# Finer-grained TensorE work in the kernel's two-group tail: gate-row products and final-norm statistic each split into two scheduled steps

A Trainium2 kernel in Tile, reviewed for correctness before it was run.

## The reference

~~~python
import jax, jax.numpy as jnp
from jax import lax
import numpy as np
D_MODEL = 1024
BATCH = 1
SEQ = 512
DEPTH = 1
DEC_BATCH = 8
DEC_SEQ = 16
PAST_LEN = 512
CHUNK = 64
Q_BLOCK = 128
N_HEADS = D_MODEL // 128
QK_NOPE = 64
QK_ROPE = 32
V_DIM = 64
KV_LORA = D_MODEL // 4
Q_LORA = 3 * KV_LORA
CONV_CH = D_MODEL // 2
CONV_W = 31
D_FF = 4 * D_MODEL
PLE_DIM = 256
ROPE_THETA = 10000.0
RMS_EPS = 1e-6
LN_EPS = 1e-5
SM_SCALE = (QK_NOPE + QK_ROPE) ** -0.5
NEG_INF = -1e30
OFF_KV = Q_LORA
OFF_KR = OFF_KV + KV_LORA
OFF_CONV = OFF_KR + QK_ROPE
OFF_GATE = OFF_CONV + 2 * CONV_CH
IN_W = OFF_GATE + 2 * D_MODEL
kernel_name = 'mla_conformer_parallel_stream_encoder_step'
def rmsnorm(x, g):
    xf = x.astype(jnp.float32)
    y = xf * lax.rsqrt(jnp.mean(xf * xf, axis=-1, keepdims=True) + RMS_EPS)
    return (y * g.astype(jnp.float32)).astype(x.dtype)
def layernorm(x, g, b):
    xf = x.astype(jnp.float32)
    mu = jnp.mean(xf, axis=-1, keepdims=True)
    xc = xf - mu
    y = xc * lax.rsqrt(jnp.mean(xc * xc, axis=-1, keepdims=True) + LN_EPS)
    return (y * g.astype(jnp.float32) + b.astype(jnp.float32)).astype(x.dtype)
def rope(x, pos):
    half = x.shape[-1] // 2
    inv = ROPE_THETA ** (-jnp.arange(half, dtype=jnp.float32) / half)
    ang = pos.astype(jnp.float32)[:, None] * inv[None, :]
    cos = jnp.cos(ang)[:, None, :]
    sin = jnp.sin(ang)[:, None, :]
    x1 = x[..., :half].astype(jnp.float32)
    x2 = x[..., half:].astype(jnp.float32)
    out = jnp.concatenate([x1 * cos - x2 * sin, x2 * cos + x1 * sin], axis=-1)
    return out.astype(x.dtype)
def attend(q_lat, q_rope, lat, kr, q_pos, k_pos):
    s = (jnp.einsum('bqhc,bkc->bhqk', q_lat, lat)
         + jnp.einsum('bqhr,bkr->bhqk', q_rope, kr)).astype(jnp.float32) * SM_SCALE
    mask = (k_pos // CHUNK)[None, :] <= (q_pos // CHUNK)[:, None]
    s = jnp.where(mask, s, NEG_INF)
    p = jax.nn.softmax(s, axis=-1).astype(lat.dtype)
    return jnp.einsum('bhqk,bkc->bqhc', p, lat)
def blocked_attend(q_lat, q_rope, lat, kr, q_pos, k_pos):
    B, T, H, C = q_lat.shape
    if T <= Q_BLOCK or T % Q_BLOCK != 0:
        return attend(q_lat, q_rope, lat, kr, q_pos, k_pos)
    nb = T // Q_BLOCK
    ql = q_lat.reshape(B, nb, Q_BLOCK, H, C).transpose(1, 0, 2, 3, 4)
    qr = q_rope.reshape(B, nb, Q_BLOCK, H, QK_ROPE).transpose(1, 0, 2, 3, 4)
    qp = q_pos.reshape(nb, Q_BLOCK)
    out = lax.map(lambda a: attend(a[0], a[1], lat, kr, a[2], k_pos), (ql, qr, qp))
    return out.transpose(1, 0, 2, 3, 4).reshape(B, T, H, C)
def encoder_layer(x, p_emb, q_pos, cache_lat, cache_kr, cache_cv,
                  norm_mix_g, w_in, q_norm_g, w_uq, kv_norm_g, w_uk, w_uv, w_attn_out,
                  conv_w, conv_b, conv_ln_g, conv_ln_b, w_conv_out, w_out,
                  norm_ffn_g, w_ff_up, w_ff_down, ple_norm_g, w_ple_gate, w_ple_proj):
    B, T, _ = x.shape
    h = rmsnorm(x, norm_mix_g)
    z = h @ w_in
    c_q = z[..., :OFF_KV]
    c_kv = z[..., OFF_KV:OFF_KR]
    k_r = z[..., OFF_KR:OFF_CONV]
    u2 = z[..., OFF_CONV:OFF_GATE]
    g = z[..., OFF_GATE:]
    q = jnp.einsum('bsc,chd->bshd', rmsnorm(c_q, q_norm_g), w_uq)
    q_nope = q[..., :QK_NOPE]
    q_rope = rope(q[..., QK_NOPE:], q_pos)
    q_lat = jnp.einsum('bshd,chd->bshc', q_nope, w_uk)
    latent = rmsnorm(c_kv, kv_norm_g)
    k_rope = rope(k_r[:, :, None, :], q_pos)[:, :, 0, :]
    if cache_lat is None:
        lat_all, kr_all, k_pos = latent, k_rope, q_pos
        u_hist = jnp.zeros((B, CONV_W - 1, CONV_CH), x.dtype)
    else:
        lat_all = jnp.concatenate([cache_lat, latent], axis=1)
        kr_all = jnp.concatenate([cache_kr, k_rope], axis=1)
        k_pos = jnp.arange(cache_lat.shape[1] + T)
        u_hist = cache_cv
    o_lat = blocked_attend(q_lat, q_rope, lat_all, kr_all, q_pos, k_pos)
    o = jnp.einsum('bshc,chd->bshd', o_lat, w_uv).reshape(B, T, N_HEADS * V_DIM)
    attn_branch = o @ w_attn_out
    u = u2[..., :CONV_CH] * jax.nn.sigmoid(u2[..., CONV_CH:])
    u_ext = jnp.concatenate([u_hist, u], axis=1)
    dw = lax.conv_general_dilated(u_ext, conv_w[:, None, :], (1,), 'VALID',
                                  dimension_numbers=('NWC', 'WIO', 'NWC'),
                                  feature_group_count=CONV_CH) + conv_b
    conv_branch = jax.nn.silu(layernorm(dw, conv_ln_g, conv_ln_b)) @ w_conv_out
    gate_a = jax.nn.sigmoid(g[..., :D_MODEL])
    gate_c = jax.nn.sigmoid(g[..., D_MODEL:])
    x = x + (gate_a * attn_branch + gate_c * conv_branch) @ w_out
    x = x + jnp.square(jax.nn.relu(rmsnorm(x, norm_ffn_g) @ w_ff_up)) @ w_ff_down
    x = x + jax.nn.sigmoid(rmsnorm(x, ple_norm_g) @ w_ple_gate) * (p_emb @ w_ple_proj)
    return x, latent, k_rope, u_ext[:, -(CONV_W - 1):]
def setup_inputs(seed: int = 0) -> dict:
    key = jax.random.key(seed)
    ks = jax.random.split(key, 32)
    f32 = jnp.float32
    L = DEPTH
    def nrm(k, shape, scale):
        return jax.random.normal(k, shape, f32) * scale
    def gain(k, n):
        return 1.0 + 0.1 * jax.random.normal(k, (L, n), f32)
    return {
        'x_prompt': nrm(ks[0], (BATCH, SEQ, D_MODEL), 1.0),
        'x_sample': nrm(ks[1], (DEC_BATCH, DEC_SEQ, D_MODEL), 1.0),
        'p_prompt': nrm(ks[2], (L, BATCH, SEQ, PLE_DIM), 1.0),
        'p_sample': nrm(ks[3], (L, DEC_BATCH, DEC_SEQ, PLE_DIM), 1.0),
        'cache_kv_latent': nrm(ks[4], (L, DEC_BATCH, PAST_LEN, KV_LORA), 1.0),
        'cache_k_rope': nrm(ks[5], (L, DEC_BATCH, PAST_LEN, QK_ROPE), 1.0),
        'cache_conv': nrm(ks[6], (L, DEC_BATCH, CONV_W - 1, CONV_CH), 0.5),
        'norm_mix_g': gain(ks[7], D_MODEL),
        'w_in': nrm(ks[8], (L, D_MODEL, IN_W), D_MODEL ** -0.5),
        'q_norm_g': gain(ks[9], Q_LORA),
        'w_uq': nrm(ks[10], (L, Q_LORA, N_HEADS, QK_NOPE + QK_ROPE), Q_LORA ** -0.5),
        'kv_norm_g': gain(ks[11], KV_LORA),
        'w_uk': nrm(ks[12], (L, KV_LORA, N_HEADS, QK_NOPE), KV_LORA ** -0.5),
        'w_uv': nrm(ks[13], (L, KV_LORA, N_HEADS, V_DIM), KV_LORA ** -0.5),
        'w_attn_out': nrm(ks[14], (L, N_HEADS * V_DIM, D_MODEL), (N_HEADS * V_DIM) ** -0.5),
        'conv_w': nrm(ks[15], (L, CONV_W, CONV_CH), CONV_W ** -0.5),
        'conv_b': nrm(ks[16], (L, CONV_CH), 0.01),
        'conv_ln_g': gain(ks[17], CONV_CH),
        'conv_ln_b': nrm(ks[18], (L, CONV_CH), 0.01),
        'w_conv_out': nrm(ks[19], (L, CONV_CH, D_MODEL), CONV_CH ** -0.5),
        'w_out': nrm(ks[20], (L, D_MODEL, D_MODEL), D_MODEL ** -0.5),
        'norm_ffn_g': gain(ks[21], D_MODEL),
        'w_ff_up': nrm(ks[22], (L, D_MODEL, D_FF), D_MODEL ** -0.5),
        'w_ff_down': nrm(ks[23], (L, D_FF, D_MODEL), D_FF ** -0.5),
        'ple_norm_g': gain(ks[24], D_MODEL),
        'w_ple_gate': nrm(ks[25], (L, D_MODEL, D_MODEL), D_MODEL ** -0.5),
        'w_ple_proj': nrm(ks[26], (L, PLE_DIM, D_MODEL), PLE_DIM ** -0.5),
        'final_norm_g': 1.0 + 0.1 * jax.random.normal(ks[27], (D_MODEL,), f32),
    }
def reference(x_prompt, x_sample, p_prompt, p_sample, cache_kv_latent, cache_k_rope, cache_conv,
              norm_mix_g, w_in, q_norm_g, w_uq, kv_norm_g, w_uk, w_uv, w_attn_out,
              conv_w, conv_b, conv_ln_g, conv_ln_b, w_conv_out, w_out,
              norm_ffn_g, w_ff_up, w_ff_down, ple_norm_g, w_ple_gate, w_ple_proj, final_norm_g):
    t_prompt = x_prompt.shape[1]
    t_sample = x_sample.shape[1]
    past = cache_kv_latent.shape[2]
    pos_p = jnp.arange(t_prompt)
    pos_s = past + jnp.arange(t_sample)
    xp, xs = x_prompt, x_sample
    lat_p, kr_p, cv_p, lat_s, kr_s, cv_s = [], [], [], [], [], []
    for i in range(DEPTH):
        lw = (norm_mix_g[i], w_in[i], q_norm_g[i], w_uq[i], kv_norm_g[i], w_uk[i], w_uv[i],
              w_attn_out[i], conv_w[i], conv_b[i], conv_ln_g[i], conv_ln_b[i], w_conv_out[i],
              w_out[i], norm_ffn_g[i], w_ff_up[i], w_ff_down[i], ple_norm_g[i], w_ple_gate[i],
              w_ple_proj[i])
        xp, a, b, c = encoder_layer(xp, p_prompt[i], pos_p, None, None, None, *lw)
        lat_p.append(a)
        kr_p.append(b)
        cv_p.append(c)
        xs, a, b, c = encoder_layer(xs, p_sample[i], pos_s, cache_kv_latent[i], cache_k_rope[i],
                                    cache_conv[i], *lw)
        lat_s.append(a)
        kr_s.append(b)
        cv_s.append(c)
    y_prompt = rmsnorm(xp, final_norm_g)
    y_sample = rmsnorm(xs, final_norm_g)
    return (y_prompt, y_sample, jnp.stack(lat_p), jnp.stack(kr_p), jnp.stack(cv_p),
            jnp.stack(lat_s), jnp.stack(kr_s), jnp.stack(cv_s))
_drawn_inputs = setup_inputs
def setup_inputs(seed=0):
    import zlib
    import numpy as np
    out = dict(_drawn_inputs(seed))
    spreads = {}
    factors = {'cache_k_rope': 2.779,
     'q_norm_g': 8.0,
     'conv_b': 8.0,
     'conv_ln_b': 8.0,
     'ple_norm_g': 4.638}
    for name, (base, spread) in spreads.items():
        noise = np.random.default_rng([zlib.crc32(name.encode()), seed]).standard_normal(out[name].shape)
        drawn = base * np.exp(spread * noise) if base else spread * noise
        out[name] = __import__('jax').numpy.asarray(drawn.astype(out[name].dtype))
    for name, factor in factors.items():
        out[name] = (out[name] * factor).astype(out[name].dtype)
    return out
~~~

## The kernel before

This version passed the check below.

Parts that the change does not touch are left out, as marked.

~~~python
from contextlib import ExitStack
import concourse.bass as bass
import concourse.tile as tile
from concourse import mybir
from concourse.masks import make_identity
from concourse._compat import with_exitstack
F32 = mybir.dt.float32
F32R = mybir.dt.float32r
AF = mybir.ActivationFunctionType
ALU = mybir.AluOpType
AX = mybir.AxisListType
P = 128
D = 1024
NP_ = 512
NB = 8
NQ = 16
NS = NB * NQ
T = NP_ + NS
HT = T // 2
NT = T // P
H = 8
DN = 64
DR = 32
HALF = DR // 2
C = 256
QL = 768
CC = 512
W = 31
HIST = W - 1
FF = 4096
PLE = 256
EPS = 1e-6
LN_EPS = 1e-5
SM_SCALE = 96 ** -0.5
NEG = -1e30
NT_RING = 9
SPLIT = 5
SO_LAG = 2.0
QR_TAPS = (4, 1)
GLU_TAPS = (0, 0, 3, 5, 5, 4)
CQ_TAPS, QN_TAPS, GATE_TAPS = (0, 0, 3, 4, 4, 4), (0, 1, 2, 4), 5
POOL_SLABS = [f"w_gate_{i}" for i in range(8)] + ["w_q_4", "w_q_5"]
FFN_SLOPE, FFN_WAIT = 0.01, 0.2
POOL_LOW = (0, 1, 2, 3)
LOCK = 0.7
SA_TAPS = 0
EXP_AT, QB = 2, "s"
KV_TAPS, KR_TAPS = 4, 2
CSQ = "DVE2"
PSCALE = "DVE2"
NORM = ("DVE2", "DVE2", "ACT")
XSUM = bass.MemoryType.PSUM
VLOW = "POOL"
COMB = "DVE2"
MERGE = "DVE2"
SQ = ("M", "M", "M", "A")
SQ2, START, SQ3 = "POOL", "POOL", "POOL"
UP_S = ("POOL", "POOL", "POOL", "DVE2")
DN_S = ("POOL", "POOL", "POOL", "POOL")
DN_T = ("POOL", "DVE2", "POOL", "POOL")
UP_PS = (1, 0)
DN_PS = (1, 1, 1, 1)
VB = 3
UP_LOW = ()
LOW_T = ("B22",)
FAST = (0, 1, 2, 3, 4, 5, 6)
W_GROUP, K_UNIT, WAIT, SLOPE = 11.5, 9.0, 0.25, 0.003
VALUES_COST = 0.8
G_MIX, G_Q, G_KV, G_FFN, G_PLE, G_FIN = 0, 8, 14, 16, 24, 32
LN_G, LN_B, CB, NCOLS = 40, 44, 48, 52
class Slots:
# ... lines 72 to 75 left out
    def get(self, shape, name, dt=F32):
        tag = self.free_.pop(0)
        t = self.pool.tile(shape, dt, tag=tag, name=name)
# ... lines 79 to 83 left out
class Plan:
# ... lines 85 to 95 left out
    def new(self, kind, pool, shape, name):
        tag = self.pools[kind].pop(0)
        t = pool.tile(shape, F32, tag=tag, name=name)
# ... lines 99 to 143 left out
def encoder_step_kernel(ctx: ExitStack, tc: tile.TileContext, a: dict, o: dict):
    nc = tc.nc
    cpool = ctx.enter_context(tc.tile_pool(name="cpool", bufs=1))
    qpool = ctx.enter_context(tc.tile_pool(name="qpool", bufs=1))
    wraw = ctx.enter_context(tc.tile_pool(name="wraw", bufs=3))
    wspl = ctx.enter_context(tc.tile_pool(name="wspl", bufs=3))
    tpool = ctx.enter_context(tc.tile_pool(name="tpool", bufs=NT_RING))
    spool = ctx.enter_context(tc.tile_pool(name="spool", bufs=10))
    psum = {}
    def psum_phase(kind):
# ... lines 154 to 156 left out
        psum["pool"] = psum["ctx"].enter_context(
            tc.tile_pool(
# ... lines 159 to 163 left out
    Q = Slots(qpool, "q", 14, 2560)
    R = Slots(cpool, "r", 2, 640)
    def tmp(shape, name, dt=F32):
        return tpool.tile(shape, dt, tag="t", name=name)
    def mm_ps(name):
        return psum["pool"].tile([P, 2, 512], F32, tag="mm", name=name)
# ... lines 170 to 173 left out
    vec = cpool.tile([P, NCOLS], F32, name="vec")
    nc.scalar.dma_start(vec, a["vec"])
    ident = cpool.tile([P, P], F32, name="ident")
    make_identity(nc, ident)
    ones = cpool.tile([P, P], F32, name="ones")
    nc.gpsimd.memset(ones, 1.0)
    cols_ = cpool.tile([P, 16], F32, name="cols")
# ... lines 181 to 216 left out
    def fetch():
        if pos[0] < len(jobs):
            src, cols, nm = jobs[pos[0]]
            pos[0] += 1
            raw = wraw.tile([P, 1024], F32, tag="raw", name=f"raw_{nm}")
            nc.sync.dma_start(raw[: src.shape[0], :cols], src)
            raws.append((raw, cols, nm))
    def prep():
# ... lines 225 to 233 left out
        hi = wspl.tile([P, 1056], F32R, tag="hi", name=f"hi_{nm}")
        lo = wspl.tile([P, 1056], F32R, tag="lo", name=f"lo_{nm}")
# ... lines 236 to 329 left out
    def small(name):
        return spool.tile([P, NT], F32, tag="st", name=name)
# ... lines 332 to 373 left out
    KR = keep[:96, 1792:2432]
# ... lines 375 to 380 left out
    def conv_ops():
        for ct in range(1, 4):
            ps = psum["pool"].tile([P, 2, 512], F32, tag="cv", name=f"cv{ct}", bufs=1)
# ... lines 384 to 443 left out
    for i in range(2):
        t = [wraw.tile([P, 1024], F32, tag="raw", name=f"raw_first{i}")]
        t += [wspl.tile([P, 1056], F32R, tag=g, name=f"{g}_first{i}") for g in ("hi", "lo")]
# ... lines 447 to 766 left out
    NK = 512 + NQ
    HK = NK // 2
    def bank(k, name, n=1):
        t = [plan.new(k, psum["pool"], [P, 512], f"{name}_{i}") for i in range(n)]
        return t if n > 1 else t[0]
# ... lines 772 to 904 left out
    def group(b):
# ... lines 906 to 1019 left out
        S = op("PE", 1.6, scores, kd + [klo, kh, kn_, qh, qlo], key, get="ss")
# ... lines 1021 to 1037 left out
    def unit(u, h, ts):
# ... lines 1039 to 1098 left out
        S = op("PE", cst[0], scores, kv_done[h // 2], key, get="p")
# ... lines 1100 to 1106 left out
    def pair_values(u, h, ts, cps):
# ... lines 1108 to 1111 left out
        def values():
            if first:
                pair["o"] = bank("o", f"o{h // 2}")
            for k in range(max(ts) + 1):
                q0 = max(0, k - ts[0]) * P
                for i, (_, s, col0) in enumerate(cps):
                    r0 = i * 64
                    nc.tensor.matmul(
# ... lines 1120 to 1123 left out
                        stop=k == max(ts),
                        skip_group_check=True,
                    )
            plan.give(*[s["pT"] for _, s, _ in cps])
# ... lines 1128 to 1135 left out
        pv = op(
            "PE",
            VALUES_COST,
            values,
# ... lines 1140 to 1200 left out
    }
    one = {}
    def qbank(name):
        return plan.new("q", psum["pool"], [P, 512], name)
    def vbank(name):
# ... lines 1206 to 1208 left out
    def r2_sum():
        one["ps"] = qbank("ps_r2")
        for t in range(NT):
            nc.tensor.matmul(
                one["ps"][:, t : t + 1], ssum2[:, t * P : (t + 1) * P], ones[:, 0:1], start=True, stop=True
            )
    def r2_mean():
        one["v"] = small("v2c")
        nc.vector.tensor_scalar(
            out=one["v"], in0=one["ps"][:, :NT], scalar1=1.0 / D, scalar2=EPS, op0=ALU.mult, op1=ALU.add
        )
        plan.give(one["ps"])
    def v_squared():
        nc.vector.scalar_tensor_tensor(out=ev2, in0=one["v"], scalar=EPS, in1=one["v"], op0=ALU.mult, op1=ALU.mult)
    def token_row(i, out, dep, key):
        bx = {}
        def diagonal():
            bx["dg"] = ring(f"dg_{i}")
            nc.vector.tensor_tensor(
                out=bx["dg"].rearrange("p (t n) -> p t n", t=NT),
                in0=ident[:, None, :].to_broadcast([P, NT, P]),
                in1=one[i][:, :, None].to_broadcast([P, NT, P]),
                op=ALU.mult,
            )
        def spread():
            bx["b"] = [qbank(f"psb_{i}{s}") for s in range(2)]
            for s in range(2):
                nc.tensor.matmul(bx["b"][s][:, :HT], ones, bx["dg"][:, s * HT : (s + 1) * HT], start=True, stop=True)
            plan.give(bx["dg"])
        def copy():
# ... lines 1239 to 1242 left out
        d1 = op("DVE2", 0.73, diagonal, [dep], key, get="t")
        d2 = op("PE", 0.6, spread, [d1], key, get="qq", put="t")
        return op("ACT", 0.7, copy, [d2], key, put="qq")
    loads = []
# ... lines 1247 to 1264 left out
    def pair(name):
        plan.pools["w"].pop()
        ts = [wspl.tile([P, 1056], F32R, tag=g, name=f"{g}_{name}") for g in ("hi", "lo")]
# ... lines 1268 to 1273 left out
    def times(fn, deps, key, get="", put="", cost=1.6):
        chain.append(op("PE", cost, fn, deps, key, get, put))
        return chain[-1]
    def weights(nm, key):
        bx = {}
        if ready:
            bx["w"] = list(ready.pop(0))
            plan.held[id(bx["w"][0])] = ("w", "w", bx["w"][0])
            return bx, []
# ... lines 1283 to 1292 left out
    def sample_values():
        bx = {}
        def prod():
            po = bx["po"] = qbank("so")
            for h in range(H):
                for ct in range(2):
# ... lines 1299 to 1307 left out
        def low():
# ... lines 1309 to 1311 left out
            Q.free(wq, qf)
        e = op("PE", 2.0, prod, [(op("-", SO_LAG, lambda: None, [], -10), 0.0)], -10, get="q")
        e = op("ACT", 0.48, high, [e], -10)
        return op("DVE", 0.6, low, [e], -10, put="q")
# ... lines 1316 to 1322 left out
    def branch_row(m, i, bx, wd, prods, key):
# ... lines 1324 to 1326 left out
        for s in order:
            def prod(s=s):
                ps = bx[m, s] = qbank(f"ao{m}{s}")
                for k in range(4):
                    wh, wl = (t[:, (4 * i + k) * P : (4 * i + k + 1) * P] for t in bx["w"])
                    for n, (w_, x_) in enumerate(((wh, ot[k][0]), (wh, ot[k][1]), (wl, ot[k][0]))):
                        nc.tensor.matmul(
                            ps[:, :HT], w_, x_[:, halves_[s]], start=k == 0 and n == 0, stop=k == 3 and n == 2
                        )
                if i == 1 and s == order[1]:
                    plan.give(bx["w"][0])
                    if m == 7:
# ... lines 1339 to 1343 left out
            k_ = key + 1.6 * order.index(s)
            d = wd + ([sampled] if s else []) + (list(prods.values()) if i == 1 and s == order[1] else [])
            prods[m, s] = times(prod, d, k_, "q", "w" if i == 1 and s == order[1] else "")
            gated[s] = op("DVE", 0.42, gate_, [chain[-1]], k_ + 2, put="q")
        last = m >= 6
        eng = "DVE2" if last else MERGE
        for s in (1, 0) if last else (None,):
# ... lines 1351 to 1355 left out
            def low(n_=n_, s=s):
                h_, l_ = (t[:, n_] for t in mg[m])
                sub(l_, sa[m][:, n_], h_.bitcast(F32))
                if m == 7 and s == 0:
                    Q.free(*sa_t, *sc_t)
            k_ = key + 3
            d = list(gated.values()) if s is None else [gated[s]]
            e = op(eng, 0.4 if last else 1.5 if eng == "POOL" else 0.73, add, d, k_)
            e = op("ACT", 0.36 if last else 0.63, high, [e], k_)
# ... lines 1365 to 1368 left out
    def out_row(m, key):
        bx, wd = weights(f"wo{m}", key - 4)
        def xload():
            bx["x"] = ring(f"xr{m}")
            nc.sync.dma_start(bx["x"], a["xT"][m * P : (m + 1) * P, :])
        xl = op("SP", 0.06, xload, [xr_done[m - 2]] if m > 1 else [], key - 8, get="t")
        added = []
        for i, s in enumerate((1, 0)):
            n_ = slice(s * HT, (s + 1) * HT)
            def prod(i=i, s=s, n_=n_):
                bx[s] = qbank(f"wo{m}{s}")
                for k in range(8):
                    wh, wl = (t[:, k * P : (k + 1) * P] for t in bx["w"])
                    for j, (w_, x_) in enumerate(((wh, mg[k][0]), (wh, mg[k][1]), (wl, mg[k][0]))):
                        nc.tensor.matmul(bx[s][:, :HT], w_, x_[:, n_], start=k == 0 and j == 0, stop=k == 7 and j == 2)
                if i == 1:
                    plan.give(bx["w"][0])
# ... lines 1386 to 1393 left out
            times(prod, wd + mg_done[s], key + 3.2 * i, "q", "w" if i == 1 else "", 3.2)
            d = [chain[-1], (xl, 2.5)] + added + mg_done[0][-1:]
            added.append(op("DVE", 0.42, evac, d, key + 3.2 * i, put="qt" if i == 1 else "q"))
            grid[m, s] = added[-1]
# ... lines 1398 to 1413 left out
    def combine(k, key):
# ... lines 1415 to 1440 left out
        def spl(name, src, deps, key, give=(), more=()):
            h_ = op("ACT", 0.36, high(name, src), deps, key)
            opnd[name] = opnd.get(name, []) + [
                h_,
                op("DVE2", 0.4, low(name, src, give), [h_] + list(more), key, put="t" * len(give)),
            ]
            return opnd[name][-1]
# ... lines 1448 to 1474 left out
    for m in range(8):
# ... lines 1476 to 1478 left out
        T_0 += 6.5
    a1 = op("PE", 0.6, r2_sum, [sq_done[-1]], T_0 + 10, get="q")
    a2 = op("DVE", 0.1, r2_mean, [a1], T_0 + 10, put="q")
    a3 = token_row("v", lambda: vrow, a2, T_0 + 10)
# ... lines 1483 to 1493 left out
    def up(n, key):
# ... lines 1495 to 1517 left out
        def s3():
            t = r1["t"]
            engines[US[2]].tensor_tensor(out=t[:, W1], in0=r0["t"][:, W1], in1=t[:, W1], op=ALU.subtract)
        def s4():
            engines[US[3]].tensor_tensor(out=bx["S"][:, W1], in0=r0["t"][:, W2], in1=bx["S2"][:, W1], op=ALU.subtract)
        def A11():
# ... lines 1524 to 1535 left out
        UL = ["POOL" if i in UP_LOW else "DVE2" for i in range(4)]
# ... lines 1537 to 1544 left out
        h = take(0.52, hi("B", W1, S2, True), [p2], k_ + 1)
        p4 = op(US[3], cost(US[3]), s4, [p2, f0, ws1] + ([h] if sv == "v" else []), k_ + 2)
        ws2 = op(SL, 0.6, lo("B", W1, S2), [h] + ([p4] if sv == "v" else []), k_ + 1)
        h2_ = op("ACT", 0.52, hi("B", W2, S), [p4, h], k_ + 2)
# ... lines 1549 to 1555 left out
        wa22 = op(UL[3], cost(UL[3]), lo("D", W1, A22, [lambda: r1["t"]], UL[3]), [h, p1, ws3], k_ + 4, put="r")
        def mul(bank, tile, c0, x, first=True, last=True, give=()):
            def go():
                if first:
                    bx[bank] = qbank(f"{bank}{n}")
                xs = operand(x)
                for k in range(4):
                    wh, wl = (t[:, c0 + k * P : c0 + (k + 1) * P] for t in bx[tile])
                    for i, (w_, x_) in enumerate(((wh, xs[k][0]), (wh, xs[k][1]), (wl, xs[k][0]))):
                        nc.tensor.matmul(
                            bx[bank][:, :HT],
                            w_,
                            x_,
                            start=first and k == 0 and i == 0,
                            stop=k == 3 and i == 2,
                            skip_group_check=True,
                        )
                for g in give:
# ... lines 1574 to 1580 left out
        def add(dst, b, i1, give=()):
# ... lines 1582 to 1584 left out
            return go
        def part(t, s):
            def go():
                if t not in bx:
# ... lines 1589 to 1595 left out
        def squares(i, s, b, deps, key, give=(), put=""):
            y = part(f"y{i}", s)
            mode = "A" if n < 4 else SQ[2 * i + s]
            src = (lambda: bx[b][:, :HT]) if b else y
# ... lines 1600 to 1612 left out
            def mult():
                nc.vector.tensor_tensor(out=dst(), in0=src(), in1=y(), op=ALU.mult)
                end()
            get = "y" if n % 2 == 0 and (i, s) == (0, 1) else ""
            if not get:
                deps = deps + [(opened[n // 2], 0.0)]
# ... lines 1619 to 1625 left out
            return e
        y00, y01, y10, y11 = (part(f"y{i}", s) for i in range(2) for s in range(2))
        u2, m5 = part("u", 0), part("u", 1)
        X = opnd
        M1 = times(mul("a", "A", 0, "B11"), [wa] + X["B11"], key, "q")
# ... lines 1631 to 1648 left out
    UNITS = ("B11", "T1", "T2", "B22", "T3", "B21", "T4")
    def convert(c, key, ready_):
# ... lines 1651 to 1676 left out
        def spl(name, src, deps, key, new=False, give=(), more=(), last=False):
            h_ = op("ACT", 0.63, high(name, src), deps + ready_, key, get="f" if new else "")
            l_ = op(
                "POOL" if name in LOW_T else "DVE2",
                1.5 if name in LOW_T else 0.73,
                low(name, src, give, last),
                [h_] + list(more),
                key,
                put="t" * len(give) + ("y" if last else ""),
# ... lines 1686 to 1706 left out
        return slots, unit, out
    h3_box = {}
    def down(c, key, opnds):
        slots, unit, fd = opnds
        W = 256
        for j in range(4):
# ... lines 1713 to 1723 left out
            def s3(r_=r_, DS=DS):
# ... lines 1725 to 1727 left out
                )
            def s4(bx=bx, r_=r_, DS=DS):
                t = bx["S"]
                engines[DS[3]].tensor_tensor(out=t[:, :W], in0=r_["t"][:, W : 2 * W], in1=t[:, W : 2 * W], op=ALU.subtract)
# ... lines 1732 to 1756 left out
            ws12 = op(SL, 0.6, lo("A", d2, S(0, 2 * W)), [h1], kw)
            p4 = op(DS[3], sc[3], s4, [ws12], kw + 2)
            h2_ = op("ACT", 0.31, hi("A", d3, S(0, W)), [h1, p4], kw + 2)
            ws4 = op(SL, 0.33, lo("A", d3, S(0, W), [lambda bx=bx: bx["S"]]), [h2_], kw + 2, put=sv)
            B = slice(0, 3 * W)
            h3_ = take(0.74, hi("B", B, raw(W, 4 * W), True), [p3], kw + 3)
            LOW_ = ("POOL", 1.85, nc.gpsimd) if j in POOL_LOW else ("DVE2", 0.87, nc.vector)
# ... lines 1764 to 1770 left out
            )
            def mul(bank, tile, c0, x, first, give="", bx=bx, j=j):
                def go():
                    if first:
                        bx[bank] = qbank(f"d{bank}{c}_{j}")
                    u_ = unit(x)
                    for n in range(2):
                        wh, wl = (t[:, c0 + n * P : c0 + (n + 1) * P] for t in bx[tile])
                        for i, (w_, x_) in enumerate(((wh, u_[:, 0, n]), (wh, u_[:, 1, n]), (wl, u_[:, 0, n]))):
                            nc.tensor.matmul(
                                bx[bank][:, :HT],
                                w_,
                                x_,
                                start=first and n == 0 and i == 0,
                                stop=n == 1 and i == 2,
                                skip_group_check=True,
                            )
                    if give:
                        plan.give(bx[give][0])
                    i = UNITS.index(x)
                    if j == 3 and (i % 2 or i == 6):
                        Q.free(slots[i // 2])
                return go
            last_m = {}
            def times_(bank, tile, c0, x, off, deps, first=False, give="", bx=bx, j=j, k_=k_):
                i = UNITS.index(x)
                p = "w" if give else ""
                if j == 3 and (i % 2 or i == 6):
                    p += "f"
                d = fd[x] + deps
                if (j, i // 2) in used:
                    d = d + [(used[j, i // 2], 0.0)]
                if j and (j - 1, i // 2) in used:
                    d = d + [(used[j - 1, i // 2], 0.0)]
                r = op("PE", 0.8, mul(bank, tile, c0, x, first, give), d, k_ + off, get="q" if first else "", put=p)
                used[j, i // 2] = r
                return r
            def evac(bank, i, s, deps, key, last=False, bx=bx, j=j):
                m = 2 * j + i
                def go():
                    d = x2[m][:, s * HT : (s + 1) * HT]
                    nc.vector.tensor_tensor(out=d, in0=bx[bank][:, :HT], in1=d, op=ALU.add)
                    if last:
                        plan.give(bx[bank])
                prev = [acc[m, s]] if (m, s) in acc else [started[m]]
                e = acc[m, s] = op("DVE", 0.42, go, deps + prev, key, put="q" if last else "")
# ... lines 1817 to 1849 left out
    def plain_down(c, key, opnds):
        fs, fd = opnds
        for j in range(4):
# ... lines 1853 to 1864 left out
            for mi in range(2):
                for s in range(2):
                    m, e_ = 2 * j + mi, 2 * mi + s
                    def mul(bx=bx, mi=mi, s=s, e_=e_, j=j):
                        ps = bx[e_] = qbank(f"pd{c}_{j}_{e_}")
                        n_ = slice(s * HT, (s + 1) * HT)
                        for b_ in range(4):
                            i, n = b_ // 2, b_ % 2
                            c0 = (4 * mi + b_) * P
                            wh, wl = (t[:, c0 : c0 + P] for t in bx["w"])
                            xh, xl = (f[:, n, i, n_] for f in fs)
                            for q_, (w_, x_) in enumerate(((wh, xh), (wh, xl), (wl, xh))):
                                nc.tensor.matmul(
                                    ps[:, :HT], w_, x_, start=b_ == 0 and q_ == 0, stop=b_ == 3 and q_ == 2
                                )
                        if e_ == 3:
# ... lines 1881 to 1888 left out
                    p_ = used["p"] = op(
                        "PE", 1.6, mul, d, k_ + 1.6 * e_, get="q", put=("w" + ("ff" if j == 3 else "")) if e_ == 3 else ""
                    )
                    prev = [acc[m, s]] if (m, s) in acc else [started[m]]
# ... lines 1893 to 1896 left out
    def finish(m, deps, key):
        bx = {}
        def fin_hi():
            if "t" not in h3_box:
                h3_box["t"], h3_box["x"] = big("h3")
                h3_box["s"] = tmp([P, T], "ssum3")
            nc.scalar.activation(h3_box["x"][m][0], x2[m], AF.Identity, scale=col(G_PLE, m))
        def fin_lo():
            h_, l_ = h3_box["x"][m]
            nc.vector.scalar_tensor_tensor(
                out=l_, in0=x2[m], scalar=col(G_PLE, m), in1=h_.bitcast(F32), op0=ALU.mult, op1=ALU.subtract
            )
        def fin_sq():
            if m == 0:
                nc.scalar.activation(h3_box["s"], x2[m], AF.Square)
            else:
                bx["sq"] = ring(f"sq3{m}")
                nc.scalar.activation(bx["sq"], x2[m], AF.Square)
        def fin_add():
            s_ = h3_box["s"]
            engines[SQ3].tensor_tensor(out=s_, in0=s_, in1=bx["sq"], op=ALU.add)
            plan.give(bx["sq"])
        g1 = op("ACT", 0.72, fin_hi, deps + ([sq_prev[0]] if m else []), key)
        g3 = op("DVE2", 0.8, fin_lo, [g1], key)
        operands3.extend([g1, g3])
        g2 = op("ACT", 0.63, fin_sq, deps + [(g1, 0.0)], key + 1, get="t" if m else "")
        reads3[m] = [g1, g2, g3]
        if m:
            sq_prev.append(op(SQ3, 1.5 if SQ3 == "POOL" else 0.73, fin_add, [g2, sq_prev[-1]], key + 1, put="t"))
        else:
            sq_prev.append(g2)
    sq_prev, operands3, reads3 = [], [], {}
    used = {}
    T_UP, T_DN = 11.4, 22.8
# ... lines 1931 to 1943 left out
    def embedding():
        one["pe"] = Q.get([P, 2, T], "pT")
        nc.sync.dma_start(one["pe"], a["pT"])
    def embedding_scale(k):
        engines[PSCALE].tensor_tensor(out=one["pe"][:, k], in0=one["pe"][:, k], in1=vrow, op=ALU.mult)
    def embedding_split():
        pl = one["pl"] = Q.get([P, 4, T], "pHL", F32R)
        nc.scalar.activation(pl[:, 0:2, :], one["pe"], AF.Identity)
    def embedding_low():
        pl = one["pl"]
        sub(pl[:, 2:4, :], one["pe"], pl[:, 0:2, :].bitcast(F32))
    pv, pv_done = {}, {}
    def embedding_products(g, key):
        bx, wd = weights(f"pp{g}", key - 4)
        prods = []
        for m in range(4 * g, 4 * g + 4):
            for s_ in range(2):
                def prod(m=m, s_=s_):
                    n_ = slice(s_ * HT, (s_ + 1) * HT)
                    bx[m, s_] = qbank(f"pp{m}{s_}")
                    for k in range(2):
                        c0 = (2 * (m % 4) + k) * P
                        wh, wl = (t[:, c0 : c0 + P] for t in bx["w"])
                        xh, xl = one["pl"][:, k, n_], one["pl"][:, 2 + k, n_]
                        for i, (w_, x_) in enumerate(((wh, xh), (wh, xl), (wl, xh))):
                            nc.tensor.matmul(bx[m, s_][:, :HT], w_, x_, start=k == 0 and i == 0, stop=k == 1 and i == 2)
                    if m % 4 == 3 and s_ == 1:
                        plan.give(bx["w"][0])
                def evac(m=m, s_=s_):
# ... lines 1973 to 1977 left out
                p_ = op(
                    "PE", 0.8, prod, wd + embedded + [(p, 0.0) for p in prods[-1:]], k_, get="q", put="w" if m % 4 == 3 and s_ == 1 else ""
                )
                prods.append(p_)
# ... lines 1982 to 1992 left out
    def r3_sum():
        one["ps3"] = qbank("ps_r3")
        for t in range(NT):
            nc.tensor.matmul(
                one["ps3"][:, t : t + 1], h3_box["s"][:, t * P : (t + 1) * P], ones[:, 0:1], start=True, stop=True
            )
        plan.pools["t"].append("t")
    def r3_mean():
        one["r3"] = small("r3c")
        nc.vector.scalar_tensor_tensor(
            out=one["r3"], in0=one["ps3"][:, :NT], scalar=1.0 / D, in1=ev2, op0=ALU.mult, op1=ALU.add
        )
        plan.give(one["ps3"])
    def r3_power():
        r = one["r3"]
        nc.gpsimd.tensor_tensor(out=r, in0=r, in1=pw[:, 0:1].to_broadcast([P, NT]), op=ALU.pow)
    e = op("PE", 0.6, r3_sum, [sq_prev[-1]], key, get="q", put="t")
    e = op("DVE", 0.3, r3_mean, [e, squared], key, put="q")
    e = op("POOL", 1.2, r3_power, [e], key)
    r3_done = token_row("r3", lambda: r3, e, key)
    added = []
    def gate_row(m, key):
        bx, wd = weights(f"pg{m}", key - 4)
        mults = []
        for s in range(2):
            n_ = slice(s * HT, (s + 1) * HT)
            def prod(s=s, n_=n_):
                bx[s] = qbank(f"pg{m}{s}")
                for k in range(8):
                    wh, wl = (t[:, k * P : (k + 1) * P] for t in bx["w"])
                    xh, xl = h3_box["x"][k]
                    for i, (w_, x_) in enumerate(((wh, xh), (wh, xl), (wl, xh))):
                        nc.tensor.matmul(bx[s][:, :HT], w_, x_[:, n_], start=k == 0 and i == 0, stop=k == 7 and i == 2)
                if s:
                    plan.give(bx["w"][0])
            def mult(s=s, n_=n_):
# ... lines 2029 to 2031 left out
                plan.give(bx[s])
            p_ = op("PE", 3.2, prod, wd + operands3, key + 3.2 * s, get="q", put="w" if s else "")
            mults.append(op("DVE", 0.42, mult, [p_, r3_done] + mults, key + 4 + 3.2 * s, get="" if s else "t", put="q"))
        def sig():
            nc.scalar.activation(bx["g"], bx["g"], AF.Sigmoid)
        def times_pv():
            nc.vector.tensor_tensor(out=bx["g"], in0=bx["g"], in1=pv[m], op=ALU.mult)
            plan.give(pv[m])
        def total():
            nc.vector.tensor_tensor(out=x2[m], in0=x2[m], in1=bx["g"], op=ALU.add)
        def square():
            if m == 0:
                one["s4"] = ring("ssum4")
                plan.give(bx["g"])
            nc.scalar.activation(bx["g"] if m else one["s4"], x2[m], AF.Square)
        def add():
            nc.gpsimd.tensor_tensor(out=one["s4"], in0=one["s4"], in1=bx["g"], op=ALU.add)
            plan.give(bx["g"])
        def pre():
            nc.scalar.activation(x2[m], x2[m], AF.Identity, scale=col(G_FIN, m))
        k_ = key + 8
        e = op("ACT", 0.63, sig, mults, k_)
        e = op("DVE2", 0.73, times_pv, [e] + pv_done[m], k_, put="t")
        e = op("DVE2", 0.73, total, [e] + reads3[m], k_)
        e = op("ACT", 0.63, square, [e], k_, get="" if m else "t", put="" if m else "t")
        scaled[m] = op("ACT", 0.72, pre, [e], k_ + 2)
        added.append(op("POOL", 1.5, add, [e, added[-1]], k_, put="t") if m else e)
    scaled = {}
    for m in range(SPLIT):
        if m == SPLIT - 1:
            embedding_products(1, key + 6.5 * (m + 1))
        gate_row(m, key + 6.5 * (m + 1 + m // (SPLIT - 1)))
    key += 6.5 * (SPLIT + 2)
    wg, gt = {}, {}
    groups = [(0, 3), (3, NT)]
    gain = {}
    def at(x):
        return key + x * SLOPE / FFN_SLOPE
    def tail(q):
        t0, t1 = groups[q]
        nt = t1 - t0
        c = slice(t0 * P, t1 * P)
        w = nt * P
        bx = {}
        def cost(a, b):
            return b if q else a
        def rows(m):
            bx["bank", m] = qbank(f"pg{m}_{q}")
            bx["ps", m] = bx["bank", m][:, :w]
            for k, (xh, xl) in enumerate(h3_box["x"]):
                wh, wl = (t[:, k * P : (k + 1) * P] for t in wg[m][0]["w"])
                for w_, x_, st_, sp in ((wh, xh, k == 0, False), (wh, xl, False, False), (wl, xh, False, k == 7)):
                    nc.tensor.matmul(bx["ps", m], w_, x_[:, c], start=st_, stop=sp)
            if q:
                plan.give(wg[m][0]["w"][0])
        def stat():
            ps = bx["st"] = qbank(f"ps_r4_{q}")[:, :nt]
            for t in range(nt):
                for i, src in enumerate((one["s4"], gt[7])):
                    nc.tensor.matmul(
                        ps[:, t : t + 1],
                        src[:, (t0 + t) * P : (t0 + t + 1) * P],
                        ones[:, 0:1],
                        start=i == 0,
                        stop=i == 1,
                        skip_group_check=True,
                    )
        def mean():
            bx["r"] = small(f"r4_{q}")[:, :nt]
            nc.vector.scalar_tensor_tensor(
                out=bx["r"], in0=bx["st"], scalar=1.0 / D, in1=ev2[:, t0:t1], op0=ALU.mult, op1=ALU.add
            )
        def power():
            r = bx["r"]
            nc.gpsimd.tensor_tensor(out=r, in0=r, in1=pw[:, 0:1].to_broadcast([P, nt]), op=ALU.pow)
        def spread():
            bx["row"] = qbank(f"psb_r4_{q}")[:, :w]
            for t in range(nt):
                nc.tensor.matmul(
                    bx["row"][:, t * P : (t + 1) * P],
                    bx["r"][:, t : t + 1].to_broadcast([P, P]),
                    ident,
                    start=True,
                    stop=True,
                )
        def scale(m):
            nc.vector.tensor_tensor(out=x2[m][:, c], in0=x2[m][:, c], in1=bx["row"], op=ALU.mult)
        def store(m):
            nc.sync.dma_start(
                o["y"][(m - 1) * P : (m + 1) * P, c].rearrange("(i p) t -> p i t", p=P),
                x2_t[m // 4][:, m % 4 - 1 : m % 4 + 1, c],
            )
        def gate(m):
            if q == 0:
                gt[m] = ring(f"pgr{m}")
            g_ = gt[m][:, c]
            nc.vector.tensor_tensor(out=g_, in0=bx["ps", m], in1=r3[:, c], op=ALU.mult)
            plan.give(bx["bank", m])
        def sig(m):
            g_ = gt[m][:, c]
            nc.scalar.activation(g_, g_, AF.Sigmoid)
        def total(m):
            g_ = gt[m][:, c]
            nc.vector.tensor_tensor(out=g_, in0=g_, in1=pv[m][:, c], op=ALU.mult)
            nc.vector.tensor_tensor(out=x2[m][:, c], in0=x2[m][:, c], in1=g_, op=ALU.add)
        def square(m):
            nc.scalar.activation(gt[m][:, c], x2[m][:, c], AF.Square)
        def add(m):
            g_ = gt[m][:, c]
            nc.gpsimd.tensor_tensor(out=one["s4"][:, c], in0=one["s4"][:, c], in1=g_, op=ALU.add)
        def pre(m):
            nc.scalar.activation(x2[m][:, c], x2[m][:, c], AF.Identity, scale=col(G_FIN, m))
        lag = 100.0 * q
        sums = []
        for m in range(SPLIT, 8):
            if q == 0:
                wg[m] = weights(f"pg{m}", at(0))
            pe = op(
                "PE",
                cost(3.91, 2.61),
                lambda m=m: rows(m),
                wg[m][1] + operands3 + gain["pe"],
                at(lag),
                get="q",
                put="w" if q else "",
            )
            gain["pe"] = [(pe, 0.0)]
            g = op(
                "DVE", cost(0.47, 0.34), lambda m=m: gate(m), [(pe, 0.2), r3_done], at(-10), get="" if q else "t", put="q"
            )
            s = op("ACT", cost(0.41, 0.31), lambda m=m: sig(m), [g], at(-10))
            t = op("DVE2", cost(0.94, 0.68), lambda m=m: total(m), [s] + reads3[m] + pv_done[m], at(-10))
            e = op("ACT", cost(0.41, 0.31), lambda m=m: square(m), [t], at(-10))
            scaled[m] = op("ACT", cost(0.41, 0.31), lambda m=m: pre(m), [e], at(0))
            sums.append(e if m == 7 else op("POOL", cost(0.96, 0.69), lambda m=m: add(m), [e, added[-1]], at(-10)))
        st_ = op("PE", 0.4, stat, sums, at(-100), get="q")
        a1 = op("DVE", 0.07, mean, [(st_, 0.2)], at(-20))
        a2 = op("POOL", cost(0.79, 0.63), power, [a1], at(-20))
        a3 = op("PE", cost(0.64, 0.85), spread, [a2], at(-100), get="q")
        prev = None
        for m in (2, 3, 0, 1, 4, 5, 6, 7):
            y = op("DVE", cost(0.53, 0.4), lambda m=m: scale(m), [(a3, 0.2), scaled[m]], at(lag + m))
            if m % 2:
                op("SP", 0.06, lambda m=m: store(m), [y, prev], at(lag))
            prev = y
    gain["pe"] = []
    tail(0)
    tail(1)
    plan.run()
_OUTS = {
    "y": (D, T),
    "lat": (C, T),
    "kr": (DR, T),
    "conv_p": (P, 4, HIST),
    "conv_s": (P, 4, NB, HIST),
}
def _layout(i):
    import numpy as np
    f = {k: np.asarray(v) for k, v in i.items()}
    def pack(w, mt=P, group=1):
        k, m = w.shape
        b = w.reshape(k // P, P, m // (mt * group), group, mt)
        return np.ascontiguousarray(b.transpose(2, 1, 3, 0, 4)).reshape(m // (mt * group), P, -1)
    def cols(v):
        return v.reshape(-1, P).T
    a = {}
    x = np.concatenate([f["x_prompt"].reshape(NP_, D), f["x_sample"].reshape(NS, D)], 0)
    a["xT"] = x.T
    pe = np.concatenate([f["p_prompt"].reshape(NP_, PLE), f["p_sample"].reshape(NS, PLE)], 0)
    a["pT"] = pe.T.reshape(2, P, T).transpose(1, 0, 2)
    lat = f["cache_kv_latent"][0]
    a["cache_V"] = lat.reshape(NB, 4, P, C).transpose(0, 2, 1, 3).reshape(NB, P, 1024)
    a["cache_T"] = lat.transpose(0, 2, 1).reshape(NB, 2, P, 512).transpose(0, 2, 1, 3).reshape(NB, P, 1024)
    a["cache_krT"] = f["cache_k_rope"][0].transpose(0, 2, 1)
    hist = np.zeros((P, 4, NB, HIST + NQ), x.dtype)
    hist[:, :, :, :HIST] = f["cache_conv"][0].transpose(2, 0, 1).reshape(4, P, NB, HIST).transpose(1, 0, 2, 3)
    a["conv_hist"] = hist
    a["conv_w"] = f["conv_w"][0].T.reshape(4, P, W).transpose(1, 0, 2).reshape(P, 4 * W)
    a["vec"] = np.concatenate(
        [cols(f[n][0]) for n in ("norm_mix_g", "q_norm_g", "kv_norm_g", "norm_ffn_g", "ple_norm_g")]
        + [cols(f["final_norm_g"])]
# ... lines 2213 to 2250 left out
    pos = np.concatenate([np.arange(NP_), np.tile(512 + np.arange(NQ), NB)]).astype(np.float32)
    inv = np.float32(10000.0) ** (-np.arange(HALF, dtype=np.float32) / np.float32(HALF))
    ang = (pos[None, :] * inv[:, None]).astype(np.float32)
    a["rope"] = np.stack([np.tile(np.cos(ang), (H, 1)), np.tile(np.sin(ang), (H, 1))], 1).astype(np.float32)
    a["rope_k"] = np.concatenate([-np.sin(ang), np.sin(ang)], 0).astype(np.float32)
    return a
def kernel(**inputs):
# ... lines 2258 to 2264 left out
    for name, v in _layout(inputs).items():
        v = _np.ascontiguousarray(v)
        arrays[f"in_{name}_dram"] = v
        a[name] = nc.dram_tensor(
            f"in_{name}_dram", v.shape, _mybir.dt.from_np(v.dtype), kind="ExternalInput"
        ).ap()
    for name, shape in _OUTS.items():
        o[name] = nc.dram_tensor(f"out_{name}_dram", shape, F32, kind="ExternalOutput").ap()
# ... lines 2273 to 2291 left out
~~~

## The change

The tail computes the last gate rows and the final RMS norm for two token groups, and its TensorE work was planned as long indivisible ops. Each gate row's product now becomes two chained ops of four contraction tiles each, so that urgent small matmuls can slip in between them. The final-norm statistic is also split. The sum over the accumulated squares `one["s4"]` is issued as soon as the earlier rows are in, and only the contribution of row 7 (`gt[7]`) waits for the last square, which shortens the critical chain to `mean`, `power` and `spread`.

~~~diff
--- before.py
+++ after.py
@@ -2074,29 +2074,30 @@
         w = nt * P
         bx = {}
         def cost(a, b):
             return b if q else a
-        def rows(m):
-            bx["bank", m] = qbank(f"pg{m}_{q}")
-            bx["ps", m] = bx["bank", m][:, :w]
-            for k, (xh, xl) in enumerate(h3_box["x"]):
+        def rows(m, part):
+            if part == 0:
+                bx["bank", m] = qbank(f"pg{m}_{q}")
+                bx["ps", m] = bx["bank", m][:, :w]
+            for k, (xh, xl) in list(enumerate(h3_box["x"]))[4 * part : 4 * part + 4]:
                 wh, wl = (t[:, k * P : (k + 1) * P] for t in wg[m][0]["w"])
                 for w_, x_, st_, sp in ((wh, xh, k == 0, False), (wh, xl, False, False), (wl, xh, False, k == 7)):
                     nc.tensor.matmul(bx["ps", m], w_, x_[:, c], start=st_, stop=sp)
-            if q:
+            if q and part:
                 plan.give(wg[m][0]["w"][0])
-        def stat():
-            ps = bx["st"] = qbank(f"ps_r4_{q}")[:, :nt]
+        def stat(i):
+            if i == 0:
+                bx["st"] = qbank(f"ps_r4_{q}")[:, :nt]
             for t in range(nt):
-                for i, src in enumerate((one["s4"], gt[7])):
-                    nc.tensor.matmul(
-                        ps[:, t : t + 1],
-                        src[:, (t0 + t) * P : (t0 + t + 1) * P],
-                        ones[:, 0:1],
-                        start=i == 0,
-                        stop=i == 1,
-                        skip_group_check=True,
-                    )
+                nc.tensor.matmul(
+                    bx["st"][:, t : t + 1],
+                    (one["s4"], gt[7])[i][:, (t0 + t) * P : (t0 + t + 1) * P],
+                    ones[:, 0:1],
+                    start=i == 0,
+                    stop=i == 1,
+                    skip_group_check=True,
+                )
         def mean():
             bx["r"] = small(f"r4_{q}")[:, :nt]
             nc.vector.scalar_tensor_tensor(
                 out=bx["r"], in0=bx["st"], scalar=1.0 / D, in1=ev2[:, t0:t1], op0=ALU.mult, op1=ALU.add
@@ -2145,27 +2146,29 @@
         sums = []
         for m in range(SPLIT, 8):
             if q == 0:
                 wg[m] = weights(f"pg{m}", at(0))
-            pe = op(
-                "PE",
-                cost(3.91, 2.61),
-                lambda m=m: rows(m),
-                wg[m][1] + operands3 + gain["pe"],
-                at(lag),
-                get="q",
-                put="w" if q else "",
-            )
-            gain["pe"] = [(pe, 0.0)]
+            for part in range(2):
+                pe = op(
+                    "PE",
+                    cost(1.96, 1.31),
+                    lambda m=m, part=part: rows(m, part),
+                    wg[m][1] + operands3 + gain["pe"],
+                    at(lag),
+                    get="" if part else "q",
+                    put="w" if q and part else "",
+                )
+                gain["pe"] = [(pe, 0.0)]
             g = op(
                 "DVE", cost(0.47, 0.34), lambda m=m: gate(m), [(pe, 0.2), r3_done], at(-10), get="" if q else "t", put="q"
             )
             s = op("ACT", cost(0.41, 0.31), lambda m=m: sig(m), [g], at(-10))
             t = op("DVE2", cost(0.94, 0.68), lambda m=m: total(m), [s] + reads3[m] + pv_done[m], at(-10))
             e = op("ACT", cost(0.41, 0.31), lambda m=m: square(m), [t], at(-10))
             scaled[m] = op("ACT", cost(0.41, 0.31), lambda m=m: pre(m), [e], at(0))
             sums.append(e if m == 7 else op("POOL", cost(0.96, 0.69), lambda m=m: add(m), [e, added[-1]], at(-10)))
-        st_ = op("PE", 0.4, stat, sums, at(-100), get="q")
+        st_ = op("PE", 0.2 * nt, lambda: stat(0), sums[:-1], at(-100), get="q")
+        st_ = op("PE", 0.2 * nt, lambda: stat(1), [st_, sums[-1]], at(-100))
         a1 = op("DVE", 0.07, mean, [(st_, 0.2)], at(-20))
         a2 = op("POOL", cost(0.79, 0.63), power, [a1], at(-20))
         a3 = op("PE", cost(0.64, 0.85), spread, [a2], at(-100), get="q")
         prev = None
~~~

## The check

The check is the build for the chip, then a run in the instruction-level simulator with its race detector on. The run must end, and the outputs must be finite and agree with the reference within bounds. The ways it can end:

A. it passes
B. a data race: two accesses to the same memory (SBUF, PSUM or DRAM) that nothing orders, a PSUM bank conflict among them
C. a semaphore race: a wait that different increments can meet, or an increment or clear that is not ordered with a wait and can change what the wait sees
D. deadlock or hang: instructions wait on each other for ever, whether the build finds the cycle, the simulator stops, or the run times out
E. NaN or inf turns up in an output or on the way
F. wrong values: finite, but they differ from the reference by more than the check allows
G. a read of memory that was never written or still holds another tile's data, or an access out of bounds
H. the build refuses the kernel: no space, an operand or instruction that the hardware rules do not allow, or a check of the builder such as low-precision accumulation
I. the chip stops the program with an error

## The review, before the run

**Gate rows in two parts.** `rows(m, 0)` takes the bank and issues k = 0..3, with `start` true only on the first matmul. `rows(m, 1)` issues k = 4..7 with `start` false, and stops at k == 7.
- The chain `gain["pe"] = [(pe, 0.0)]` puts part 1 after part 0. `gate(m)` depends on the last `pe`, which is part 1.
- Whatever TensorE runs between the parts writes other banks, because this bank stays held until `plan.give(bx["bank", m])`. The written-bits of the open group therefore survive.
- `get="" if part else "q"` matches the single `qbank` call. `put="w" if q and part else ""` matches `if q and part: plan.give(...)`. Part 1 needs no new slot, so holding a bank between the parts cannot deadlock.

**Statistic in two parts.** This is the place that deserves the least trust. All `nt` columns of `bx["st"]` lie in one bank, with 128 output partitions, so every matmul here covers the same four quadrants.

The Trainium skill's PSUM page says that a matmul with the first-in-group flag clears the written-bits of the whole 2 KiB bank on the quadrants it writes, leaving the data. A later matmul without the flag adds where the bit is set and overwrites where it is clear.

The old loop ran t outside and i inside. Column t was started and finished before column t+1 was started, so the later clearing did no harm. The new order runs all starts first. For q = 0, nt = 3:
- `stat(0)`, t=0: start; bit of column 0 set.
- t=1: start; bank bits cleared, only column 1 set.
- t=2: start; bank bits cleared, only column 2 set.
- `stat(1)`, t=0: `start=i == 0` is false and bit 0 is clear. It overwrites, and the `one["s4"]` sum is lost.
- t=1: overwrites likewise.
- t=2: bit set, adds correctly.

For q = 1, nt = 2: column 0 is overwritten and column 1 is right. So token tiles 0, 1 and 3 of five keep only the squares of row 7, and tiles 2 and 4 are right.

`mean` then sees roughly one eighth of the true sum. If the eight row tiles carry similar energy, the reciprocal root is about √8 ≈ 2.8 times too large. `scale` multiplies `x2` by it, so `y` is off by about that factor on 384 of 640 tokens. The values stay finite, because the remaining sum is positive. `skip_group_check=True` removes the simulator's chance to object to interleaved groups.

**Ordering and races.** Both stat ops run on TensorE, and the second depends on the first and on `sums[-1]`. `mean` depends on the second. `s4` is complete for the group after `sums[:-1]`, whose adds share the Pool engine. Tile adds the semaphores, and no new cross-engine pair appears. Safe.

**Build hazard.** `(one["s4"], gt[7])[i]` evaluates `gt[7]` even when i is 0. For q = 0 that entry is created in `gate(7)`, and `stat(0)` no longer depends on it. If the planner emitted `stat(0)` first, Python would raise a KeyError. From the end of row 6, the listed costs give a chain of about 3.4 µs plus default lags, against 3.92 + 0.2 µs until `gate(7)`. The planner's lag and selection code is left out, so this stays open. For q = 1 the entry should already exist.

**Banks.** The statistic's bank is taken a little earlier, but it was never given back before either. The total demand of two stat and two spread banks is unchanged.

**Uninitialised reads.** Every column is written before `mean` reads it, and there is no NaN source. `spread` and `r2_sum` also start once per column in one bank, but each is a complete single-matmul group, so they are safe.

Chances: A 7%, B 1%, C 1%, D 1%, E 1%, F 80%, G 1%, H 7%, I 1%.

Forecast: F.

## The result

The version gave wrong values.

~~~text
output 0 (1, 512, 1024): relative error 1.612e+00 (under 2e-2 is asked for); farthest at (0, 217, 940): -17.725914001464844 for -5.815378665924072
output 1 (8, 16, 1024): relative error 1.897e-06 (under 2e-2 is asked for); farthest at (3, 3, 875): -0.32226407527923584 for -0.322280615568161
output 2 (1, 1, 512, 256): relative error 5.939e-07 (under 2e-2 is asked for); farthest at (0, 0, 145, 230): 3.335531711578369 for 3.3355371952056885
output 3 (1, 1, 512, 32): relative error 5.916e-07 (under 2e-2 is asked for); farthest at (0, 0, 53, 15): -2.4147844314575195 for -2.4147794246673584
output 4 (1, 1, 30, 512): relative error 6.788e-07 (under 2e-2 is asked for); farthest at (0, 0, 9, 462): 2.266806125640869 for 2.2668092250823975
output 5 (1, 8, 16, 256): relative error 5.936e-07 (under 2e-2 is asked for); farthest at (0, 3, 14, 171): -2.754944086074829 for -2.754939317703247
output 6 (1, 8, 16, 32): relative error 6.046e-07 (under 2e-2 is asked for); farthest at (0, 6, 8, 15): 2.073967695236206 for 2.0739636421203613
output 7 (1, 8, 30, 512): relative error 5.064e-07 (under 2e-2 is asked for); farthest at (0, 4, 25, 31): 1.3135490417480469 for 1.3135524988174438
~~~

## Why

**The fault.** It lies in the loop order of the new `stat(i)` together with its flag `start=i == 0`. All columns of `bx["st"]` come from one `qbank`, and each matmul writes one column on 128 partitions. Every matmul therefore touches the same bank and the same four quadrants.

The Trainium skill's PSUM page states that a matmul opening a group clears the written-bits of the whole 2 KiB bank on the quadrants it writes, and leaves the data alone. A later matmul without that flag adds where the bit is set and overwrites where it is clear.

The old code ran `for t` outside and the two sources inside. Column t was opened and closed before column t+1 was opened, so the next clearing hit a finished sum. The new code opens every column in `stat(0)` and adds to them only in `stat(1)`.

**Counting it out.** `groups = [(0, 3), (3, NT)]` with NT = 5.
- Group 0, `stat(0)`: t=0 sets bit 0. The start at t=1 clears it and sets bit 1. The start at t=2 clears that and sets bit 2.
- Group 0, `stat(1)`: columns 0 and 1 are overwritten with the `gt[7]` sum. Column 2 adds correctly.
- Group 1: column 0 (token tile 3) is overwritten. Column 1 (token tile 4) adds correctly.

Token tiles 0, 1 and 3 lose everything in `one["s4"]`, that is, the squares of rows 0 to 6. Tiles 2 and 4 are right.

**The message fits.** The layout puts the 512 prompt tokens first, so output 0 is tiles 0 to 3 and output 1 is tile 4. Output 1 is right at 1.897e-06, as the count demands. The farthest element of output 0 is token 217, in tile 1, which the count marks as wrong. Its ratio is 17.7259 / 5.8154 ≈ 3.05, with the sign kept. A row scale 3.05 times too large means that about 1 / 9.3 of the mean square survived, close to one row tile in eight.

If the relative error is a norm ratio, three wrong tiles of four with a factor near √8 give (2.83 − 1) · √0.75 ≈ 1.58, against 1.612 reported. The metric is not shown, so this is support only.

**What has nothing to do with it.** The split of `rows` opens its bank once, at k == 0. Output 1 passes through the split rows for group 1 and is right. The new costs, dependencies and `get`/`put` strings concern the schedule and the slots. The remaining outputs are not written by the tail.

**Smallest repair (not run).** Open the bank once, with `start=i == 0 and t == 0`. The first matmul clears the bits. The other columns of `stat(0)` find clear bits and overwrite, and `stat(1)` finds set bits and adds. The PSUM page gives this idiom for groups on disjoint columns, so it would cure the fault and keep the split. `skip_group_check=True` is already present.

**Not settled.** No run shows the error tile by tile, so tile 2 being right and tiles 0 and 3 being wrong rest on the count. No repair was run.

## On a chip

Yes, a chip would be harmed in the same way: the Trainium skill's PSUM page reports, as measured on trn2, that a second group's opening matmul makes the first group's next matmul overwrite its partial sum, and that no error is raised. The kernel would end normally with three of the five token tiles scaled wrongly. It was not run on a chip.

## The review in hindsight

The review forecast F and named the cause. The deciding step was to write down the written-bits after each matmul in the new order and compare that with the old order, where t ran outside. That gave tiles 0, 1 and 3 wrong and tiles 2 and 4 right. It agrees with a correct output 1 and a worst element in tile 1. The estimate of about 2.8 for the factor is close to the 3.05 seen at one element.

The build hazard it left open, `gt[7]` looked up when i is 0, did not strike: the build finished and outputs were compared. That lookup still relies on the planner emitting `gate(7)` for group 0 first, so the remark keeps its value.

## What to carry to other kernels

When an accumulation in PSUM is split into "start all" and "finish all", check whether several groups, each opened with its own start flag, are now open in one bank and quadrant; disjoint columns do not protect such groups, because each start clears the written-bits of the whole bank on the quadrants it writes. Swapping the two loops is enough to turn a correct kernel into a wrong one. Trace the bits column by column for the smallest count above one: the last column opened comes out right, so a test that looks only at that column would miss the fault. Where `skip_group_check=True` is set, do this by hand.
